# A change to a kernel

A Trainium2 kernel in raw Bass. Each change is traced through the code before it is run; then its result is given, and at the end why.

## The inputs

From the reference program:

~~~python
D_MODEL = 1024
BATCH = 1
SEQ = 256
DEPTH = 1
DEC_BATCH = 1
DEC_SEQ = 1024
PAST_LEN = 128
N_ATTN_HEADS = 8
N_KV_HEADS = 2
ATTN_HEAD_DIM = 64
WINDOW = 128
ATTN_BLOCK = 128
ROPE_THETA = 10000.0
N_GLA_HEADS = 4
GLA_KEY_DIM = 64
GLA_VALUE_DIM = 128
GLA_GATE_RANK = 16
GLA_GATE_NORMALIZER = 16.0
GLA_CHUNK = 64
D_FF = 2816
EPS = 1e-6
ATTN_Q = N_ATTN_HEADS * ATTN_HEAD_DIM
ATTN_KV = N_KV_HEADS * ATTN_HEAD_DIM
GLA_QK = N_GLA_HEADS * GLA_KEY_DIM
GLA_V = N_GLA_HEADS * GLA_VALUE_DIM
MIX_WIDTH = ATTN_Q + GLA_V
IN_SPLIT_OFFSETS = [ATTN_Q, ATTN_Q + ATTN_KV, ATTN_Q + 2 * ATTN_KV, ATTN_Q + 2 * ATTN_KV + GLA_QK, ATTN_Q + 2 * ATTN_KV + 2 * GLA_QK, ATTN_Q + 2 * ATTN_KV + 2 * GLA_QK + GLA_V, ATTN_Q + 2 * ATTN_KV + 2 * GLA_QK + 2 * GLA_V, ATTN_Q + 2 * ATTN_KV + 2 * GLA_QK + 2 * GLA_V + GLA_GATE_RANK]
IN_PROJ_WIDTH = ATTN_Q + 2 * ATTN_KV + 2 * GLA_QK + 2 * GLA_V + 2 * GLA_GATE_RANK
kernel_name = 'hymba_swa_gla_macaron_encoder'
def setup_inputs(seed: int = 0) -> dict:
    key = jax.random.key(seed)
    ks = jax.random.split(key, 24)
    f32 = jnp.float32
    def w(k, shape, fan_in):
        return jax.random.normal(k, shape, f32) * (fan_in ** -0.5)
    def gain(k, shape):
        return 1.0 + 0.01 * jax.random.normal(k, shape, f32)
    return {
        'x_prompt': jax.random.normal(ks[0], (BATCH, SEQ, D_MODEL), f32),
        'x_sample': jax.random.normal(ks[1], (DEC_BATCH, DEC_SEQ, D_MODEL), f32),
        'norm_ffn1': gain(ks[2], (DEPTH, D_MODEL)),
        'w_ffn1_gate': w(ks[3], (DEPTH, D_MODEL, D_FF), D_MODEL),
        'w_ffn1_up': w(ks[4], (DEPTH, D_MODEL, D_FF), D_MODEL),
        'w_ffn1_down': w(ks[5], (DEPTH, D_FF, D_MODEL), D_FF),
        'norm_mix': gain(ks[6], (DEPTH, D_MODEL)),
        'w_in': w(ks[7], (DEPTH, D_MODEL, IN_PROJ_WIDTH), D_MODEL),
        'attn_sink': 0.5 * jax.random.normal(ks[8], (DEPTH, N_ATTN_HEADS), f32),
        'w_gla_decay_fwd': w(ks[9], (DEPTH, GLA_GATE_RANK, GLA_QK), GLA_GATE_RANK),
        'b_gla_decay_fwd': 0.1 * jax.random.normal(ks[10], (DEPTH, GLA_QK), f32),
        'w_gla_decay_bwd': w(ks[11], (DEPTH, GLA_GATE_RANK, GLA_QK), GLA_GATE_RANK),
        'b_gla_decay_bwd': 0.1 * jax.random.normal(ks[12], (DEPTH, GLA_QK), f32),
        'gla_out_norm': gain(ks[13], (DEPTH, GLA_VALUE_DIM)),
        'w_out': w(ks[14], (DEPTH, MIX_WIDTH, D_MODEL), MIX_WIDTH),
        'norm_ffn2': gain(ks[15], (DEPTH, D_MODEL)),
        'w_ffn2_gate': w(ks[16], (DEPTH, D_MODEL, D_FF), D_MODEL),
        'w_ffn2_up': w(ks[17], (DEPTH, D_MODEL, D_FF), D_MODEL),
        'w_ffn2_down': w(ks[18], (DEPTH, D_FF, D_MODEL), D_FF),
        'norm_final': gain(ks[19], (D_MODEL,)),
    }
def setup_inputs(seed=0):
    import zlib
    import numpy as np
    out = dict(_drawn_inputs(seed))
    spreads = {}
    factors = {'norm_ffn1': 8.0,
     'norm_mix': 6.739,
     'attn_sink': 8.0,
     'b_gla_decay_fwd': 4.622,
     'b_gla_decay_bwd': 4.784,
     'gla_out_norm': 8.0,
     'norm_ffn2': 8.0,
     'norm_final': 5.676}
    for name, (base, spread) in spreads.items():
        noise = np.random.default_rng([zlib.crc32(name.encode()), seed]).standard_normal(out[name].shape)
        drawn = base * np.exp(spread * noise) if base else spread * noise
        out[name] = __import__('jax').numpy.asarray(drawn.astype(out[name].dtype))
    for name, factor in factors.items():
        out[name] = (out[name] * factor).astype(out[name].dtype)
    return out
~~~

## The kernel

This version passes the check below. Parts that the changes do not touch are left out, as marked.

~~~python
from contextlib import ExitStack
import concourse.bass as bass
import numpy as np
from concourse import mybir
F32 = mybir.dt.float32
F32R = mybir.dt.float32r
BF16 = mybir.dt.bfloat16
ALU = mybir.AluOpType
ACT = mybir.ActivationFunctionType
AX = mybir.AxisListType
P = 128
D_MODEL = 1024
KT = D_MODEL // P
SEQS = (256, 1024)
TOK = sum(SEQS)
TT = TOK // P
D_FF = 2816
GROUPS = D_FF // (2 * P)
CHUNKS = ((0, 512), (512, 512), (1024, 256))
NCH = len(CHUNKS)
# ... lines 21 to 23 left out
HEADS, KV, HD = 8, 2, 64
HPG = HEADS // KV
GLA_HEADS, DK, DV, RANK = 4, 64, 128, 16
GATE_NORM = 16.0
C = 64
SEQ_CHUNKS = tuple(s // C for s in SEQS)
ROW_AK = HEADS * HD
ROW_AV = ROW_AK + KV * HD
ROW_GQ = ROW_AV + KV * HD
ROW_GK = ROW_GQ + GLA_HEADS * DK
ROW_GV = ROW_GK + GLA_HEADS * DK
ROW_GG = ROW_GV + GLA_HEADS * DV
# ... lines 36 to 45 stand in the diff
def build(nc, x_prompt, x_sample, norm_ffn1, w_ffn1_gate, w_ffn1_up, w_ffn1_down, norm_mix, w_in, attn_sink,
          w_gla_decay_fwd, b_gla_decay_fwd, w_gla_decay_bwd, b_gla_decay_bwd, gla_out_norm, w_out, norm_ffn2,
# ... lines 48 to 50 left out
    with ctx:
        def sb(name, shape, dt=F32, scope=ctx):
            return scope.enter_context(nc.sbuf_tensor(name, shape, dt))
        def sem(name):
            return ctx.enter_context(nc.semaphore(name))
# ... lines 56 to 59 left out
        ident = sb("ident", [P, P])
        ident_bf = sb("ident_bf", [P, P], BF16)
# ... lines 62 to 68 stand in the diff
            hid_hi = sb("hid_hi", [P, 2, TOK], F32R, s)
            hid_lo = sb("hid_lo", [P, 2, TOK], F32R, s)
            scaled_g, scaled_u, silu, prod = ([sb(f"{n}{j}", [P, 512], scope=s) for j in range(2)]
                                              for n in ("scaled_g", "scaled_u", "silu", "prod"))
# ... lines 73 to 78 stand in the diff
            normed = [sb(f"normed{j}", [P, KT, P], scope=s) for j in range(2)]
        o_raw = sb("o_raw", [P, KT, TOK])
        with ExitStack() as s:
# ... lines 82 to 104 stand in the diff
            grs = [sb(f"grs{j}", [P, 512], scope=s) for j in range(3)]
        with ExitStack() as s:
# ... lines 107 to 109 left out
            kT = sb("kT", [HD, KV, TOK + 2 * P], scope=s)
            vN = sb("vN", [P, TT + 2, P], scope=s)
# ... lines 112 to 119 left out
            with ExitStack() as r:
                vT = sb("vT", [P, TOK], scope=r)
                k_sw = sb("k_sw", [HD, KV, TOK], scope=r)
                window_f = sb("window_f", [P, TT, 2, P], scope=r)
# ... lines 124 to 129 stand in the diff
        w_loaded = [sem(f"w_loaded{s}") for s in range(RAW)]
        w_hi_ready, w_lo_ready = sem("w_hi_ready"), sem("w_lo_ready")
        LO = RAW
        x_loaded = [sem(f"x_loaded{j}") for j in range(4)]
        x_turned, x_kept_act, x_kept_dve = sem("x_turned"), sem("x_kept_act"), sem("x_kept_dve")
        def named(prefix, names):
            return {k: sem(f"{prefix}_{k}") for k in names.split()}
        norm_names = "square sum mean sqrt rstd hi lo"
        N1, NM, N2, NF = (named(n, norm_names) for n in ("norm_ffn1", "norm_mix", "norm_ffn2", "norm_final"))
        ffn_names = "gate_used gu_done gate_rs up_rs silu prod hid_hi hid_lo dn_done dn_added"
        A1, A2 = named("ffn1", ffn_names), named("ffn2", ffn_names)
# ... lines 141 to 150 stand in the diff
                          "pT_act pT_dve pv o_nat oT o_kept")
        S_FREE, P_FREE, PT_FREE, ON_FREE, OT_FREE = 8, 4, 1, 2, 1
# ... lines 153 to 169 stand in the diff
            sp.dma_start(ident[:, :], c_ident).then_inc(ld_const, 16)
# ... lines 171 to 175 left out
            with nc.allow_non_contiguous_dma(reason="small parameter columns"):
# ... lines 177 to 185 stand in the diff
                sp.dma_start(w_raw[slot][:, :, 0:cols], src).then_inc(w_loaded[slot], 16)
            def ffn_units(base, wg, wu, wd, i):
# ... lines 188 to 196 left out
            for j, src in enumerate((col_unit(w_ffn1_gate, P), col_unit(w_ffn1_up, P),
                                     row_unit(w_ffn1_down, 0), row_unit(w_ffn1_down, P)), 2):
# ... lines 199 to 231 stand in the diff
            sp.wait_ge(gn["gated"], NCH * GLA_HEADS)
            ak = proj[ROW_AK:ROW_AK + KV * HD, :].rearrange("(g d) n -> d g n", d=HD)
            aq = proj[0:HEADS * HD, :].rearrange("(h d) n -> d h n", d=HD)
            halves = [(slice(a * HD // 2, (a + 1) * HD // 2), slice((1 - a) * HD // 2, (2 - a) * HD // 2)) for a in range(2)]
            sp.dma_start(kT[:, :, P:P + TOK], ak).then_inc(T["ld"], 16)
            for to, of in halves:
                sp.dma_start(k_sw[to, :, :], ak[of, :, :]).then_inc(T["ld"], 16)
# ... lines 239 to 264 left out
        def _(pool):
            pool.sem_inc(w_lo_ready, LO)
            def split_lo(unit, slot):
                pool.wait_ge(w_hi_ready, unit + 1)
                nc.gpsimd.tensor_tensor(w_lo[slot][:, :, :], w_raw[slot][:, :, :], w_hi[slot][:, :, :].bitcast(F32),
                                        ALU.subtract).then_inc(w_lo_ready, 1)
            early = U_OUT + RAW
            with pool.Fori(0, early // 3) as i:
                for j in range(3):
# ... lines 274 to 279 stand in the diff
                    b = 2 * i + p
                    cols = bass.ds(b * P, P)
                    pool.wait_ge(t_ld[p], 48 * i + 48)
                    nc.gpsimd.tensor_tensor(q_in[p][:, :, :], q_in[p][:, :, :],
                                            cos[:, cols].unsqueeze(1).to_broadcast([HD, HEADS, P]),
                                            ALU.mult).then_inc(T["qcos"], 1)
# ... lines 286 to 299 left out
        @block.scalar
# ... lines 301 to 306 stand in the diff
            def split_hi(unit, slot):
                uses = 16 * (unit // RAW + 1) if isinstance(unit, int) else unit
                act.wait_ge(w_loaded[slot], uses)
                nc.scalar.activation(w_hi[slot][:, :, :], w_raw[slot][:, :, :], ACT.Copy).then_inc(w_hi_ready, 1)
            def loads_of(base, per, i, j):
                return 16 * (base // RAW + j // RAW + 1) + 16 * (per // RAW) * i
            def gained_hi(N, gain, c, k):
                c0, n = CHUNKS[c]
                nc.scalar.activation(h_hi[:, k, c0:c0 + n], xT[:, k, c0:c0 + n], ACT.Copy,
                                     scale=gains[:, gain, k:k + 1]).then_inc(N["hi"], 1)
# ... lines 317 to 379 left out
            roots(N1)
# ... lines 381 to 429 stand in the diff
                nc.scalar.activation(gg[:, h, :], gg[:, h, :], ACT.Silu).then_inc(gn["silu"], 1)
            for h in range(GLA_HEADS):
                for c, (c0, n) in enumerate(CHUNKS):
                    r = NCH * h + c
                    if h:
                        act.wait_ge(gn["sum"], r - NCH + 1)
# ... lines 436 to 504 left out
        def _(dve):
# ... lines 506 to 576 left out
            def to_mix(c):
                for k in range(KT):
                    gained_lo(NM, 1, c, k, KT * c + k)
                if c:
                    mean(NM, c - 1, SUMS[c - 1])
            ffn(A1, N1, to_mix)
# ... lines 583 to 608 stand in the diff
                dve.wait_ge(G["log"], h + 1)
                v.tensor_tensor_scan(gla_b[fw, :], reset[fw, :], gla_z[fw, :], 0.0, ALU.mult, ALU.add
# ... lines 611 to 657 stand in the diff
                    dve.wait_ge(gn["sum"], NCH * h + c + 1)
                    v.tensor_scalar(grs[c][:, 0:n], ps[:, c, 0:n], 1.0 / DV, EPS, ALU.mult, ALU.add
                                    ).then_inc(gn["mean"], 1)
# ... lines 661 to 743 left out
            for c, (c0, n) in enumerate(CHUNKS):
                invert(NF, c)
                dve.wait_ge(NF["rstd"], c + 1)
                for t in range(c0 // P, (c0 + n) // P):
# ... lines 748 to 750 left out
                    for k in range(KT):
                        v.scalar_tensor_tensor(out=normed[t % 2][:, k, :], in0=xT[:, k, cols],
                                               scalar=gains[:, 3, k:k + 1], in1=rstd[:, cols],
                                               op0=ALU.mult, op1=ALU.mult).then_inc(y_scaled, 1)
        @block.tensor
        def _(pe):
            mm = nc.tensor.matmul
# ... lines 758 to 763 stand in the diff
                mm(out, hi, rhs_hi, start=first, stop=False)
                mm(out, hi, rhs_lo, start=False, stop=False)
                return mm(out, lo, rhs_hi, start=False, stop=last)
            def project(bank, c, wslot, width=P):
                c0, n = CHUNKS[c]
                for k in range(KT):
                    last = mm3(ps[0:width, bank, 0:n], wslot, k, h_hi[:, k, c0:c0 + n], h_lo[:, k, c0:c0 + n],
                               k == 0, k == KT - 1, width)
                return last
# ... lines 773 to 818 left out
            for c, (c0, n) in enumerate(CHUNKS):
# ... lines 820 to 830 left out
                if c:
# ... lines 832 to 898 stand in the diff
                for c, (c0, n) in enumerate(CHUNKS):
                    pe.wait_ge(gn["square"], NCH * h + c + 1)
                    if h:
                        pe.wait_ge(gn["mean"], NCH * (h - 1) + c + 1)
                    mm(ps[:, c, 0:n], ones[:, :], gsq[c][:, 0:n], start=True, stop=True).then_inc(gn["sum"], 1)
# ... lines 904 to 986 left out
def shape_constants():
    half = HD // 2
# ... lines 989 to 996 left out
    last = [SEQS[0] // P - 1, TT - 1]
# ... lines 998 to 1001 left out
    same = j // C == i // C
    masks = np.stack([same & (i >= j), same & (i < j)]).astype(np.float32)
    reset = np.ones((P, TOK), np.float32)
# ... lines 1005 to 1011 left out
def kernel(**inputs):
# ... lines 1013 to 1015 left out
    arrays, args = {}, []
    for name, a in [(n, inputs[n]) for n in _INS] + list(shape_constants().items()):
        a = np.ascontiguousarray(a)
        arrays[f"in_{name}"] = a
# ... lines 1020 to 1026 stand in the diff
~~~

## The check

Each version is built for the chip and then run in the instruction-level simulator with its race detector on. The run must end, and the outputs must be finite and agree with the reference within bounds. A version can fail by a data race, a semaphore race, a deadlock, NaN or inf, wrong values, a read of memory that it has not written, or a refusal by the build. The simulator fills memory that was never written with NaN and refuses most reads of bytes that still belong to an earlier tile.

## Change 1, to the kernel above

~~~diff
--- before.py
+++ after.py
@@ -36,10 +36,10 @@
 ROW_R = ROW_GG + GLA_HEADS * DV
 IN_W = ROW_R + 2 * RANK
 IN_TILES = IN_W // P
+ROW_E = IN_TILES * P
 RAW, SPLIT = 3, 3
 U_IN = 6 * GROUPS
-U_TAIL = U_IN + IN_TILES
-U_OUT = U_TAIL + 1
+U_OUT = U_IN + 1 + IN_TILES
 U_FFN2 = U_OUT + KT
 U_END = U_FFN2 + 6 * GROUPS
 NEG = -1e30
@@ -62,7 +62,6 @@
         ones = sb("ones", [P, P])
         gains = sb("gains", [P, 4, KT])
         gla_gain = sb("gla_gain", [P, 1])
-        decay_bias = sb("decay_bias", [P, GLA_HEADS])
         sinks = sb("sinks", [P, HEADS])
         neg_sinks = sb("neg_sinks", [P, HEADS])
         with ExitStack() as s:
@@ -73,6 +72,15 @@
         with ExitStack() as s:
             stage = [sb(f"stage{j}", [P, TOK], scope=s) for j in range(3)]
         with ExitStack() as s:
+            s.enter_context(nc.sbuf_tensor("under_stage", [P, 3, TOK], F32))
+            rT = sb("rT", [2 * RANK + 1, TOK], scope=s)
+            reset = sb("reset", [P, TOK], scope=s)
+            gla_z = sb("gla_z", [P, TOK], scope=s)
+            gla_t = sb("gla_t", [P, TOK], scope=s)
+            gla_b = sb("gla_b", [P, TOK], scope=s)
+        with ExitStack() as s:
+            gla_s = [sb(f"gla_s{j}", [P, DV, TOK // C], scope=s) for j in range(2)]
+        with ExitStack() as s:
             x_in = [sb(f"x_in{j}", [P, D_MODEL], scope=s) for j in range(4)]
         with ExitStack() as s:
             y_out = [sb(f"y_out{j}", [P, D_MODEL], scope=s) for j in range(2)]
@@ -82,23 +90,21 @@
             h_hi = sb("h_hi", [P, KT, TOK], F32R, s)
             h_lo = sb("h_lo", [P, KT, TOK], F32R, s)
             rstd = sb("rstd", [P, TOK], scope=s)
-            square = [sb(f"square{j}", [P, CHUNKS[j][1]], scope=s) for j in range(NCH)]
+            with ExitStack() as r:
+                square = [sb(f"square{j}", [P, CHUNKS[j][1]], scope=r) for j in range(NCH)]
+            w_dec = sb("w_dec", [2 * RANK + 1, P], scope=s)
         with ExitStack() as s:
             gq = [sb(f"gq{j}", [P, TOK], scope=s) for j in range(2)]
-            gk = [sb(f"gk{j}", [P, TOK], scope=s) for j in range(2)]
-            gvT = [sb(f"gvT{j}", [P, TOK], scope=s) for j in range(2)]
-            w_dec = [sb(f"w_dec{j}", [2 * RANK, P], scope=s) for j in range(2)]
-            gla_z = sb("gla_z", [P, TOK], scope=s)
-            gla_t = sb("gla_t", [P, TOK], scope=s)
-            gla_b = sb("gla_b", [P, TOK], scope=s)
-            gla_vn = sb("gla_vn", [P, TT, DV], scope=s)
+            e_fw = [sb(f"e_fw{j}", [P, TOK], scope=s) for j in range(2)]
+            k_in = [sb(f"k_in{j}", [P, TOK], scope=s) for j in range(2)]
+            k_out = [sb(f"k_out{j}", [P, TOK], scope=s) for j in range(2)]
+            gk = sb("gk", [P, TOK], scope=s)
+            gvT = sb("gvT", [P, TOK], scope=s)
+            gla_vn = [sb(f"gla_vn{j}", [P, TT, DV], scope=s) for j in range(2)]
             gla_kn = sb("gla_kn", [P, TT, P], scope=s)
-            gla_a = sb("gla_a", [P, TT, P], scope=s)
-            gla_dec = sb("gla_dec", [P, TOK // C], scope=s)
-            gla_s = sb("gla_s", [P, TOK // C + 2 * len(SEQS), DV], scope=s)
+            gla_a = [sb(f"gla_a{j}", [P, TT, P], scope=s) for j in range(2)]
+            gla_dec = sb("gla_dec", [P, DV, TOK // C], scope=s)
             masks = sb("masks", [P, 2, P], scope=s)
-            reset = sb("reset", [P, TOK], scope=s)
-            rT = sb("rT", [2 * RANK, TOK], scope=s)
         with ExitStack() as s:
             gg = sb("gg", [P, GLA_HEADS, TOK], scope=s)
             gsq = [sb(f"gsq{j}", [P, 512], scope=s) for j in range(3)]
@@ -124,6 +130,7 @@
         MX, NEGM, DSINK, SUM, ESINK, RDEN = range(6)
         ps = ctx.enter_context(nc.psum_tensor("ps", [P, 8, 512], F32))
         GU, DN = 0, 4
+        O_BANKS = (2, 3, 7)
         SUMS = (2, 3, 2)
         psf = ps[:, :, :].rearrange("p b n -> p (b n)")
         ld_const, const_bf, const_ones, const_neg = (sem(n) for n in ("ld_const", "const_bf", "const_ones", "const_neg"))
@@ -141,10 +148,11 @@
         GU_FREE, DN_USED, DN_FREE = 2, 1, 4
         in_done, in_moved = sem("in_done"), sem("in_moved")
         IN_USED, IN_FREE = 2 * NCH, NCH
+        GATE_FREE = NCH
         in_stored = [sem(f"in_stored{j}") for j in range(3)]
         o_hi, o_lo, out_done, out_added = (sem(n) for n in ("o_hi", "o_lo", "out_done", "out_added"))
-        G = named("gla", "ld_once zeroed gate z abs exp ln log scan eb enb qe edge diff es ks ke vT vN kT kN scores "
-                         "masked_f masked_b masked u state o o_kept")
+        G = named("gla", "zeroed ones w_ld ld_reset ld_masks gate z abs exp ln log scan eb enb diff es e_stored ld_k ld_v "
+                         "qe ks ke decay s_zeroed vT vN kT kN scores masked_f masked_b masked u u_fw u_bw state o o_kept")
         g_ld = [sem(f"gla_ld{j}") for j in range(2)]
         gn = named("gla_norm", "ld silu square sum mean sqrt rstd scaled gated")
         T = named("attn", "ld pads cosd sind keys vT vN window qcos qsin qrot s max negm dsink p es den rden turned "
@@ -153,17 +161,15 @@
         t_ld = [sem(f"attn_ld{j}") for j in range(2)]
         y_scaled, y_turned, y_kept = sem("y_scaled"), sem("y_turned"), sem("y_kept")
         y_stored = [sem(f"y_stored{j}") for j in range(2)]
-        N_CONST_LD = 9
+        N_CONST_LD = 7
         def col_unit(w, col, cols=P):
             return w[0].rearrange("(k p) n -> p k n", p=P)[:, :, bass.ds(col, cols)]
         def row_unit(w, row):
             return w[0][bass.ds(row, P), :].rearrange("p (k n) -> p k n", k=KT)
-        seq_slot = (0, SEQ_CHUNKS[0] + 2)
-        seq_chunk0 = (0, SEQ_CHUNKS[0])
-        def state_slot(n):
-            s = 0 if n < SEQ_CHUNKS[0] else 1
-            return seq_slot[s] + 1 + n - seq_chunk0[s]
-        u_col = (lambda n: (2 + n % 2) * 512 + n // 2 * P, lambda n: (4 + 2 * (n % 2)) * 512 + n // 2 * P)
+        def u_col(n):
+            return (2 + 3 * (n % 2)) * 512 + n // 2 * DV
+        first_chunks = (0, SEQ_CHUNKS[0])
+        last_chunks = (SEQ_CHUNKS[0] - 1, TOK // C - 1)
         block = ctx.enter_context(nc.Block())
         @block.sync
         def _(sp):
@@ -177,9 +183,6 @@
                 for n, g in enumerate((norm_ffn1[0], norm_mix[0], norm_ffn2[0], norm_final)):
                     sp.dma_start(gains[:, n, :], g.rearrange("(k p) -> p k", p=P)).then_inc(ld_const, 16)
                 sp.dma_start(gla_gain[:, :], gla_out_norm.rearrange("a p -> p a")).then_inc(ld_const, 16)
-                for half, b in enumerate((b_gla_decay_fwd, b_gla_decay_bwd)):
-                    sp.dma_start(decay_bias[half * DK:(half + 1) * DK, :],
-                                 b[0].rearrange("(h d) -> d h", d=DK)).then_inc(ld_const, 16)
             sp.dma_start(sinks[:, :], attn_sink[0:1, :].to_broadcast([P, HEADS])).then_inc(ld_const, 16)
             def load_unit(unit, slot, src, cols=P):
                 sp.wait_ge(w_lo_ready, unit + 1)
@@ -199,33 +202,45 @@
                 load_unit(j, j % RAW, src)
             with sp.Fori(1, GROUPS) as i:
                 ffn_units(0, w_ffn1_gate, w_ffn1_up, w_ffn1_down, i)
+            load_unit(U_IN, 0, col_unit(w_in, ROW_R, 2 * RANK), 2 * RANK)
             with sp.Fori(0, IN_TILES // 3) as i:
                 for j in range(3):
-                    load_unit(U_IN + 3 * i + j, j, col_unit(w_in, i * 3 * P + j * P))
-            load_unit(U_TAIL, U_TAIL % RAW, col_unit(w_in, IN_TILES * P, 2 * RANK), 2 * RANK)
+                    load_unit(U_IN + 1 + 3 * i + j, (1 + j) % RAW, col_unit(w_in, i * 3 * P + j * P))
             for u in range(U_OUT, U_OUT + RAW):
                 load_unit(u, u % RAW, col_unit(w_out, (u - U_OUT) * P))
             for j in range(3):
-                sp.wait_ge(in_stored[j], 16 + 16 * len(range(j, IN_TILES + 1, 3)))
+                sp.wait_ge(in_stored[j], 16 + 16 * IN_TILES // 3)
+            sp.wait_ge(G["e_stored"], 48 * (GLA_HEADS + 1))
             sp.wait_ge(in_done, IN_USED + NCH * (IN_TILES + 1))
-            sp.dma_start(rT[:, :], proj[ROW_R:ROW_R + 2 * RANK, :]).then_inc(G["ld_once"], 16)
-            sp.dma_start(reset[:, :], c_reset).then_inc(G["ld_once"], 16)
-            sp.dma_start(masks[:, :, :], c_gla_masks.rearrange("m p n -> p m n")).then_inc(G["ld_once"], 16)
-            sp.wait_ge(G["zeroed"], 6)
-            def gla_loads(h, p):
+            def gla_loads(h):
+                p = h % 2
                 for half in range(2):
                     rows = slice(half * DK, (half + 1) * DK)
                     sp.dma_start(gq[p][rows, :], proj[h * DK + ROW_GQ:(h + 1) * DK + ROW_GQ, :]).then_inc(g_ld[p], 16)
-                    sp.dma_start(gk[p][rows, :], proj[h * DK + ROW_GK:(h + 1) * DK + ROW_GK, :]).then_inc(g_ld[p], 16)
-                    wd = (w_gla_decay_fwd, w_gla_decay_bwd)[half]
-                    sp.dma_start(w_dec[p][half * RANK:(half + 1) * RANK, rows],
-                                 wd[0][:, h * DK:(h + 1) * DK]).then_inc(g_ld[p], 16)
-                sp.dma_start(gvT[p][:, :], proj[h * DV + ROW_GV:(h + 1) * DV + ROW_GV, :]).then_inc(g_ld[p], 16)
-            for h in range(GLA_HEADS):
-                if h >= 2:
-                    sp.wait_ge(G["o"], NCH * (h - 1))
-                    sp.wait_ge(G["ke"], h - 1)
-                gla_loads(h, h % 2)
+                for e, to in enumerate((e_fw, k_in, k_out)):
+                    row = ROW_E + (3 * h + e) * P
+                    sp.dma_start(to[p][:, :], proj[row:row + P, :]).then_inc(g_ld[p], 16)
+            def load_k(h):
+                for half in range(2):
+                    sp.dma_start(gk[half * DK:(half + 1) * DK, :], proj[h * DK + ROW_GK:(h + 1) * DK + ROW_GK, :]
+                                 ).then_inc(G["ld_k"], 16)
+            def load_v(h):
+                sp.dma_start(gvT[:, :], proj[h * DV + ROW_GV:(h + 1) * DV + ROW_GV, :]).then_inc(G["ld_v"], 16)
+            load_v(0)
+            load_k(0)
+            gla_loads(0)
+            sp.dma_start(masks[:, :, :], c_gla_masks.rearrange("m p n -> p m n")).then_inc(G["ld_masks"], 16)
+            gla_loads(1)
+            for h in range(1, GLA_HEADS):
+                sp.wait_ge(G["vT"], NCH * h)
+                load_v(h)
+                sp.wait_ge(G["ks"], h)
+                sp.wait_ge(G["ke"], h)
+                load_k(h)
+                if h + 1 < GLA_HEADS:
+                    sp.wait_ge(G["o"], NCH * h)
+                    sp.wait_ge(G["decay"], 4 * h)
+                    gla_loads(h + 1)
             sp.wait_ge(G["o"], NCH * GLA_HEADS)
             for h in range(GLA_HEADS):
                 sp.dma_start(gg[:, h, :], proj[ROW_GG + h * DV:ROW_GG + (h + 1) * DV, :]).then_inc(gn["ld"], 16)
@@ -274,6 +289,29 @@
                     split_lo(3 * i + j, j)
             for u in range(early // 3 * 3, early):
                 split_lo(u, u % 3)
+            for h in range(GLA_HEADS):
+                p = h % 2
+                pool.wait_ge(g_ld[p], 80 * (h // 2 + 1))
+                pool.wait_ge(G["ld_k"], 32 * (h + 1))
+                nc.gpsimd.tensor_tensor(k_out[p][:, :], gk[:, :], k_out[p][:, :], ALU.mult).then_inc(G["ks"], 1)
+                nc.gpsimd.tensor_tensor(k_in[p][:, :], gk[:, :], k_in[p][:, :], ALU.mult).then_inc(G["ke"], 1)
+                if h == 0:
+                    pool.wait_ge(G["s_zeroed"], 9)
+                else:
+                    pool.wait_ge(G["state"], 2 * h)
+                pool.wait_ge(G["ke"], h + 1)
+                for s, (a, b) in enumerate(zip(first_chunks, last_chunks)):
+                    n = b - a
+                    if s:
+                        pool.wait_ge(G["decay"], 4 * h + 2)
+                    nc.gpsimd.tensor_copy(gla_dec[0:DK, :, a + 1:b + 1],
+                                          e_fw[p][0:DK, a * C + C - 1:b * C:C].unsqueeze(1).to_broadcast([DK, DV, n])
+                                          ).then_inc(G["decay"], 1)
+                    pool.wait_ge(G["decay"], 4 * h + 2 * s + 1)
+                    nc.gpsimd.tensor_copy(gla_dec[DK:P, :, a:b],
+                                          e_fw[p][DK:P, (a + 1) * C:b * C + 1:C].unsqueeze(1).to_broadcast([DK, DV, n])
+                                          ).then_inc(G["decay"], 1)
+                pool.wait_ge(G["decay"], 4 * h + 4)
             pool.wait_ge(T["keys"], 1)
             with pool.Fori(0, TT // 2) as i:
                 for p in range(2):
@@ -301,6 +339,8 @@
         def _(act):
             for j in range(3):
                 act.sem_inc(in_stored[j], 16)
+            act.sem_inc(G["e_stored"], 48)
+            act.sem_inc(G["z"], GATE_FREE)
             act.sem_inc(T["p"], P_FREE)
             act.sem_inc(T["pT_act"], PT_FREE)
             act.sem_inc(T["o_kept"], OT_FREE)
@@ -381,49 +421,90 @@
             with act.Fori(0, GROUPS) as i:
                 ffn_body(A1, 0, i)
             ffn_end(A1, NM, 1)
-            def in_unit(i, j, v, tail=False):
-                act.wait_ge(in_done, IN_USED + NCH * v - NCH)
+            act.dma_start(reset[:, :], c_reset).then_inc(G["ld_reset"], 16)
+            act.wait_ge(G["zeroed"], 1)
+            def split_ahead(i, j, w):
+                act.wait_ge(in_done, IN_USED + NCH * w - NCH)
                 act.wait_ge(w_loaded[(j + 1) % RAW], loads_of(U_IN, 3, i, j + 1))
                 nc.scalar.activation(w_hi[(j + 1) % SPLIT][:, :, :], w_raw[(j + 1) % RAW][:, :, :],
                                      ACT.Copy).then_inc(w_hi_ready, 1)
-                act.wait_ge(in_moved, IN_FREE + NCH * v + NCH)
-                rows = 2 * RANK if tail else P
-                act.dma_start(proj[bass.ds(v * P, rows), :], stage[j][0:rows, :]).then_inc(in_stored[j], 16)
-            with act.Fori(0, IN_TILES // 3) as i:
-                for j in range(3):
-                    in_unit(i, j, 3 * i + j)
-            in_unit(IN_TILES // 3, 0, IN_TILES, tail=True)
-            act.wait_ge(in_done, IN_USED + NCH * IN_TILES)
-            split_hi(U_OUT + 1, (U_OUT + 1) % SPLIT)
-            act.wait_ge(in_done, IN_USED + NCH * (IN_TILES + 1))
-            split_hi(U_OUT + 2, (U_OUT + 2) % SPLIT)
-            for h in range(GLA_HEADS):
-                for c, (c0, n) in enumerate(CHUNKS):
-                    act.wait_ge(G["gate"], NCH * h + c + 1)
-                    nc.scalar.activation(gla_z[:, c0:c0 + n], ps[:, c, 0:n], ACT.Identity,
-                                         bias=decay_bias[:, h:h + 1]).then_inc(G["z"], 1)
-                act.wait_ge(G["z"], NCH * (h + 1))
+            def store(j, w):
+                act.wait_ge(in_moved, IN_FREE + NCH * w + NCH)
+                act.dma_start(proj[bass.ds((w - 1) * P, P), :], stage[j][:, :]).then_inc(in_stored[j], 16)
+            def load_decay(h):
+                act.wait_ge(G["gate"], NCH * h + NCH)
+                for half, (wd, bd) in enumerate(((w_gla_decay_fwd, b_gla_decay_fwd), (w_gla_decay_bwd, b_gla_decay_bwd))):
+                    act.dma_start(w_dec[2 * RANK:2 * RANK + 1, half * DK:(half + 1) * DK],
+                                  bd[:, bass.ds(h * DK, DK)]).then_inc(G["w_ld"], 16)
+                    act.dma_start(w_dec[half * RANK:(half + 1) * RANK, half * DK:(half + 1) * DK],
+                                  wd[0][:, bass.ds(h * DK, DK)]).then_inc(G["w_ld"], 16)
+            def log_gate(h):
+                act.wait_ge(G["e_stored"], 48 * h + 48)
+                for c, (c0, n) in enumerate(CHUNKS):
+                    act.wait_ge(G["gate"], NCH * h + NCH + c + 1)
+                    nc.scalar.activation(gla_z[:, c0:c0 + n], ps[:, c, 0:n], ACT.Copy).then_inc(G["z"], 1)
+                act.wait_ge(G["z"], GATE_FREE + NCH * h + NCH)
                 nc.scalar.activation(gla_t[:, :], gla_z[:, :], ACT.Abs).then_inc(G["abs"], 1)
                 act.wait_ge(G["abs"], h + 1)
                 nc.scalar.activation(gla_t[:, :], gla_t[:, :], ACT.Exp, scale=-1.0).then_inc(G["exp"], 1)
                 act.wait_ge(G["exp"], h + 1)
                 nc.scalar.activation(gla_t[:, :], gla_t[:, :], ACT.Ln, bias=1.0).then_inc(G["ln"], 1)
-                for c, (c0, n) in enumerate(CHUNKS):
-                    act.wait_ge(G["vT"], NCH * h + c + 1)
-                    nc.scalar.copy(gla_vn[:, c0 // P:(c0 + n) // P, :],
-                                   ps[:, 4 + c, 0:n].rearrange("p (t d) -> p t d", d=DV)).then_inc(G["vN"], 1)
-                act.wait_ge(G["scan"], 2 * (h + 1))
+            def decays(h):
+                act.wait_ge(G["scan"], 2 * h + 2)
                 nc.scalar.activation(gla_t[:, :], gla_b[:, :], ACT.Exp, scale=1.0 / GATE_NORM).then_inc(G["eb"], 1)
-                nc.scalar.activation(gla_z[:, :], gla_b[:, :], ACT.Exp, scale=-1.0 / GATE_NORM).then_inc(G["enb"], 1)
-                act.wait_ge(G["diff"], 2 * (h + 1))
-                nc.scalar.activation(gla_t[:, :], gla_t[:, :], ACT.Exp, scale=1.0 / GATE_NORM).then_inc(G["es"], 1)
-                for c, (c0, n) in enumerate(CHUNKS):
-                    act.wait_ge(G["kT"], NCH * h + c + 1)
-                    nc.scalar.copy(gla_kn[:, c0 // P:(c0 + n) // P, :],
-                                   ps[:, 4 + c, 0:n].rearrange("p (t d) -> p t d", d=P)).then_inc(G["kN"], 1)
+                act.wait_ge(G["diff"], 2 * h + 2)
+                nc.scalar.activation(gla_z[:, :], gla_z[:, :], ACT.Exp, scale=1.0 / GATE_NORM).then_inc(G["es"], 1)
+                act.wait_ge(G["eb"], h + 1)
+                nc.scalar.activation(gla_b[:, :], gla_b[:, :], ACT.Exp, scale=-1.0 / GATE_NORM).then_inc(G["enb"], 1)
+                act.wait_ge(G["enb"], h + 1)
+                act.wait_ge(G["es"], h + 1)
+                for e, decay in enumerate((gla_t, gla_b, gla_z)):
+                    act.dma_start(proj[bass.ds(h * 3 * P + (ROW_E + e * P), P), :], decay[:, :]
+                                  ).then_inc(G["e_stored"], 16)
+            split_ahead(0, 0, 0)
+            with act.Fori(0, GLA_HEADS) as i:
+                load_decay(i)
+                split_ahead(i, 1, 3 * i + 1)
+                store(0, 3 * i + 1)
+                split_ahead(i, 2, 3 * i + 2)
+                log_gate(i)
+                store(1, 3 * i + 2)
+                split_ahead(i, 3, 3 * i + 3)
+                decays(i)
+                store(2, 3 * i + 3)
+            with act.Fori(GLA_HEADS, IN_TILES // 3) as i:
+                for j in range(3):
+                    split_ahead(i, j + 1, 3 * i + (j + 1))
+                    store(j, 3 * i + (j + 1))
+            act.wait_ge(in_done, IN_USED + NCH * IN_TILES)
+            split_hi(U_OUT + 1, (U_OUT + 1) % SPLIT)
+            act.wait_ge(in_done, IN_USED + NCH * (IN_TILES + 1))
+            split_hi(U_OUT + 2, (U_OUT + 2) % SPLIT)
+            def turned(h, name, done, to):
+                for c, (c0, n) in enumerate(CHUNKS):
+                    act.wait_ge(G[name], NCH * h + c + 1)
+                    nc.scalar.copy(to[:, c0 // P:(c0 + n) // P, :],
+                                   ps[:, 4 + c, 0:n].rearrange("p (t d) -> p t d", d=P)).then_inc(G[done], 1)
+            turned(0, "vT", "vN", gla_vn[0])
+            turned(0, "kT", "kN", gla_kn)
+            act.wait_ge(G["s_zeroed"], 9)
+            for h in range(GLA_HEADS):
+                if h >= 2:
+                    act.wait_ge(G["o"], NCH * (h - 1))
+                act.wait_ge(G["u"], h + 1)
+                for start, parity in ((0, 0), (1, 1)):
+                    for a, b in zip(first_chunks, last_chunks):
+                        n = len(range(a + start, b, 2))
+                        col = u_col(a + start)
+                        nc.scalar.copy(gla_s[h % 2][0:DK, :, a + start + 1:b + 1:2],
+                                       psf[0:DK, col:col + n * DV].rearrange("p (n d) -> p d n", d=DV)
+                                       ).then_inc(G["u_fw"], 1)
+                if h + 1 < GLA_HEADS:
+                    turned(h + 1, "vT", "vN", gla_vn[(h + 1) % 2])
+                    turned(h + 1, "kT", "kN", gla_kn)
                 for c, (c0, n) in enumerate(CHUNKS):
                     act.wait_ge(G["o"], NCH * h + c + 1)
-                    nc.scalar.copy(o_raw[:, 4 + h, c0:c0 + n], ps[:, 2 + c % 2, 0:n]).then_inc(G["o_kept"], 1)
+                    nc.scalar.copy(o_raw[:, 4 + h, c0:c0 + n], ps[:, O_BANKS[c], 0:n]).then_inc(G["o_kept"], 1)
             act.wait_ge(G["o_kept"], NCH * GLA_HEADS)
             act.wait_ge(gn["ld"], 16 * GLA_HEADS)
             for h in range(GLA_HEADS):
@@ -583,26 +664,23 @@
             mean(NM, NCH - 1, SUMS[NCH - 1])
             for c in range(NCH):
                 invert(NM, c)
-            def in_unit(i, j, vv, rows=P):
+            dve.wait_ge(NM["sum"], KT * NCH)
+            v.memset(w_dec[:, :], 0.0).then_inc(G["zeroed"], 1)
+            dve.wait_ge(A1["dn_done"], DN_USED + 24 * GROUPS)
+            v.memset(rT[2 * RANK:2 * RANK + 1, :], 1.0).then_inc(G["ones"], 1)
+            for c, (c0, n) in enumerate(CHUNKS):
+                dve.wait_ge(in_done, IN_USED + c + 1)
+                dve.wait_ge(NM["rstd"], c + 1)
+                v.tensor_tensor(rT[0:2 * RANK, c0:c0 + n], rstd[0:2 * RANK, c0:c0 + n], ps[0:2 * RANK, 4 + c, 0:n], ALU.mult
+                                ).then_inc(in_moved, 1)
+            def in_unit(i, j, w):
                 dve.wait_ge(in_stored[j], 16 + 16 * i)
                 for c, (c0, n) in enumerate(CHUNKS):
-                    dve.wait_ge(in_done, IN_USED + NCH * vv + c + 1)
-                    dve.wait_ge(NM["rstd"], c + 1)
-                    v.tensor_tensor(stage[j][0:rows, c0:c0 + n], rstd[0:rows, c0:c0 + n], ps[0:rows, 4 + c, 0:n],
+                    dve.wait_ge(in_done, IN_USED + NCH * w + c + 1)
+                    v.tensor_tensor(stage[j][:, c0:c0 + n], rstd[:, c0:c0 + n], ps[:, 4 + c, 0:n],
                                     ALU.mult).then_inc(in_moved, 1)
-            with dve.Fori(0, IN_TILES // 3) as i:
-                for j in range(3):
-                    in_unit(i, j, 3 * i + j)
-            in_unit(IN_TILES // 3, 0, IN_TILES, 2 * RANK)
-            for p in range(2):
-                v.memset(w_dec[p][:, :], 0.0).then_inc(G["zeroed"], 1)
-            for s, n in enumerate(SEQ_CHUNKS):
-                v.memset(gla_s[0:DK, seq_slot[s] + 1, :], 0.0).then_inc(G["zeroed"], 1)
-                v.memset(gla_s[DK:P, seq_slot[s] + n, :], 0.0).then_inc(G["zeroed"], 1)
-            dve.wait_ge(G["ld_once"], 48)
             fw, bw = slice(0, DK), slice(DK, P)
-            for h in range(GLA_HEADS):
-                p = h % 2
+            def cumulate(h):
                 dve.wait_ge(G["ln"], h + 1)
                 v.scalar_tensor_tensor(out=gla_z[:, :], in0=gla_z[:, :], scalar=0.0, in1=gla_t[:, :],
                                        op0=ALU.min, op1=ALU.subtract).then_inc(G["log"], 1)
@@ -611,47 +689,74 @@
                                      ).then_inc(G["scan"], 1)
                 v.tensor_tensor_scan(gla_b[bw, ::-1], reset[bw, ::-1], gla_z[bw, ::-1], 0.0, ALU.mult, ALU.add
                                      ).then_inc(G["scan"], 1)
-                dve.wait_ge(G["eb"], h + 1)
-                v.scalar_tensor_tensor(out=gq[p][:, :], in0=gq[p][:, :], scalar=DK ** -0.5, in1=gla_t[:, :],
-                                       op0=ALU.mult, op1=ALU.mult).then_inc(G["qe"], 1)
-                v.tensor_copy(gla_dec[fw, :], gla_t[fw, C - 1:TOK:C]).then_inc(G["edge"], 1)
-                v.tensor_copy(gla_dec[bw, :], gla_t[bw, 0:TOK:C]).then_inc(G["edge"], 1)
-                dve.wait_ge(G["qe"], h + 1)
-                dve.wait_ge(G["edge"], 2 * (h + 1))
+                dve.wait_ge(G["scan"], 2 * h + 2)
                 for rows, edge in ((fw, C - 1), (bw, 0)):
                     bc = gla_b[rows, :].rearrange("p (n c) -> p n c", c=C)
-                    v.tensor_tensor(gla_t[rows, :].rearrange("p (n c) -> p n c", c=C),
+                    v.tensor_tensor(gla_z[rows, :].rearrange("p (n c) -> p n c", c=C),
                                     bc[:, :, edge:edge + 1].to_broadcast([DK, TOK // C, C]), bc,
                                     ALU.subtract).then_inc(G["diff"], 1)
-                dve.wait_ge(G["es"], h + 1)
-                v.tensor_tensor(gla_t[:, :], gk[p][:, :], gla_t[:, :], ALU.mult).then_inc(G["ks"], 1)
-                dve.wait_ge(G["enb"], h + 1)
-                v.tensor_tensor(gla_z[:, :], gk[p][:, :], gla_z[:, :], ALU.mult).then_inc(G["ke"], 1)
+            dve.wait_ge(G["ld_reset"], 16)
+            with dve.Fori(0, GLA_HEADS) as i:
+                in_unit(i, 0, 3 * i + 1)
+                in_unit(i, 1, 3 * i + 2)
+                cumulate(i)
+                in_unit(i, 2, 3 * i + 3)
+            with dve.Fori(GLA_HEADS, IN_TILES // 3) as i:
+                for j in range(3):
+                    in_unit(i, j, 3 * i + (j + 1))
+            for j in range(3):
+                dve.wait_ge(in_stored[j], 16 + 16 * IN_TILES // 3)
+            dve.wait_ge(in_done, IN_USED + NCH * (IN_TILES + 1))
+            for a, b in zip(first_chunks, last_chunks):
+                for t in gla_s:
+                    v.memset(t[fw, :, a:a + 1], 0.0).then_inc(G["s_zeroed"], 1)
+                    v.memset(t[bw, :, b:b + 1], 0.0).then_inc(G["s_zeroed"], 1)
+            v.memset(gla_dec[:, :, :], 0.0).then_inc(G["s_zeroed"], 1)
+            dve.wait_ge(G["ld_masks"], 16)
+            def query(h):
+                p = h % 2
+                dve.wait_ge(g_ld[p], 80 * (h // 2 + 1))
+                v.scalar_tensor_tensor(out=gq[p][:, :], in0=gq[p][:, :], scalar=DK ** -0.5, in1=e_fw[p][:, :],
+                                       op0=ALU.mult, op1=ALU.mult).then_inc(G["qe"], 1)
+            def mask(h):
+                a = gla_a[h % 2]
                 for c, (c0, n) in enumerate(CHUNKS):
                     t0, t1 = c0 // P, (c0 + n) // P
                     dve.wait_ge(G["scores"], NCH * h + c + 1)
-                    back = gla_b[:, c0:c0 + n].rearrange("p (t i) -> p t i", i=P)
-                    for d, out, name in ((0, gla_a[:, t0:t1, :], "masked_f"), (1, back, "masked_b")):
+                    back = ps[:, 1, 0:n].rearrange("p (t i) -> p t i", i=P)
+                    for d, out, name in ((0, a[:, t0:t1, :], "masked_f"), (1, back, "masked_b")):
                         v.tensor_tensor(out, ps[:, d, 0:n].rearrange("p (t i) -> p t i", i=P),
                                         masks[:, d:d + 1, :].to_broadcast([P, t1 - t0, P]), ALU.mult
                                         ).then_inc(G[name], 1)
                     dve.wait_ge(G["masked_f"], NCH * h + c + 1)
                     dve.wait_ge(G["masked_b"], NCH * h + c + 1)
-                    v.tensor_tensor(gla_a[:, t0:t1, :], gla_a[:, t0:t1, :], back, ALU.add).then_inc(G["masked"], 1)
-                dve.wait_ge(G["edge"], 2 * (h + 1))
-                done = 2 * (TOK // C) * h
-                for s, n_chunks in enumerate(SEQ_CHUNKS):
-                    dve.wait_ge(G["u"], 2 * h + s + 1)
-                    for n in range(n_chunks):
-                        for rows, m, to in ((fw, n, 1), (bw, n_chunks - 1 - n, -1)):
-                            if done >= 2 + 2 * (TOK // C) * h:
-                                dve.wait_ge(G["state"], done - 1)
-                            slot, uc = seq_slot[s] + 1 + m, u_col[s](m)
-                            v.scalar_tensor_tensor(
-                                out=gla_s[rows, slot + to, :], in0=gla_s[rows, slot, :],
-                                scalar=gla_dec[rows, seq_chunk0[s] + m:seq_chunk0[s] + m + 1],
-                                in1=psf[rows, uc:uc + DV], op0=ALU.mult, op1=ALU.add).then_inc(G["state"], 1)
-                            done += 1
+                    v.tensor_tensor(a[:, t0:t1, :], a[:, t0:t1, :], back, ALU.add).then_inc(G["masked"], 1)
+            query(0)
+            mask(0)
+            for h in range(GLA_HEADS):
+                s = gla_s[h % 2]
+                if h + 1 < GLA_HEADS:
+                    query(h + 1)
+                if h >= 2:
+                    dve.wait_ge(G["o"], NCH * (h - 1))
+                dve.wait_ge(G["u"], h + 1)
+                for start in range(2):
+                    for a, b in zip(first_chunks, last_chunks):
+                        n0 = a + 1 + start
+                        n = len(range(n0, b + 1, 2))
+                        col = u_col(n0)
+                        v.tensor_copy(s[bw, :, n0 - 1:b:2], psf[bw, col:col + n * DV].rearrange("p (n d) -> p d n", d=DV)
+                                      ).then_inc(G["u_bw"], 1)
+                dve.wait_ge(G["decay"], 4 * h + 4)
+                dve.wait_ge(G["u_bw"], 4 * h + 4)
+                flat, dec = s[:, :, :].rearrange("p d n -> p (d n)"), gla_dec[:, :, :].rearrange("p d n -> p (d n)")
+                v.tensor_tensor_scan(flat[bw, ::-1], dec[bw, ::-1], flat[bw, ::-1], 0.0, ALU.mult, ALU.add
+                                     ).then_inc(G["state"], 1)
+                dve.wait_ge(G["u_fw"], 4 * h + 4)
+                v.tensor_tensor_scan(flat[fw, :], dec[fw, :], flat[fw, :], 0.0, ALU.mult, ALU.add
+                                     ).then_inc(G["state"], 1)
+                if h + 1 < GLA_HEADS:
+                    mask(h + 1)
             dve.wait_ge(gn["silu"], GLA_HEADS)
             for h in range(GLA_HEADS):
                 for c, (c0, n) in enumerate(CHUNKS):
@@ -758,6 +863,7 @@
             for A in (A1, A2):
                 pe.sem_inc(A["dn_done"], DN_USED)
             pe.sem_inc(in_done, IN_USED)
+            pe.sem_inc(G["gate"], NCH)
             pe.sem_inc(T["s"], S_FREE)
             def mm3(out, wslot, wk, rhs_hi, rhs_lo, first, last, width=P):
                 hi, lo = w_hi[wslot][:, wk, 0:width], w_lo[wslot][:, wk, 0:width]
@@ -832,67 +938,82 @@
                     sums(N1, c - 1, SUMS[c - 1])
             sums(N1, NCH - 1, SUMS[NCH - 1])
             ffn(A1, N1, 0, NM)
-            def in_unit(j, vv, width=P):
-                pe.wait_ge(w_lo_ready, LO + U_IN + vv + 1)
+            def in_unit(slot, w, width=P):
+                pe.wait_ge(w_lo_ready, LO + U_IN + w + 1)
                 for c in range(NCH):
                     h_ready(NM, c)
-                    pe.wait_ge(in_moved, NCH * vv + c + 1)
-                    project(4 + c, c, j, width).then_inc(in_done, 1)
-            with pe.Fori(0, IN_TILES // 3) as i:
+                    pe.wait_ge(in_moved, NCH * w + c + 1)
+                    project(4 + c, c, slot, width).then_inc(in_done, 1)
+            def gates(h):
+                pe.wait_ge(G["w_ld"], 64 * h + 64)
+                pe.wait_ge(G["z"], NCH * h + GATE_FREE)
+                for c, (c0, n) in enumerate(CHUNKS):
+                    mm(ps[:, c, 0:n], w_dec[:, :], rT[:, c0:c0 + n], start=True, stop=True).then_inc(G["gate"], 1)
+            in_unit(0, 0, 2 * RANK)
+            pe.wait_ge(in_moved, IN_FREE + NCH)
+            pe.wait_ge(G["ones"], 1)
+            pe.wait_ge(NM["mean"], NCH)
+            with pe.Fori(0, GLA_HEADS) as i:
+                in_unit(1, 3 * i + 1)
+                gates(i)
+                in_unit(2, 3 * i + 2)
+                in_unit(0, 3 * i + 3)
+            with pe.Fori(GLA_HEADS, IN_TILES // 3) as i:
                 for j in range(3):
-                    in_unit(j, 3 * i + j)
-            in_unit(0, IN_TILES, 2 * RANK)
-            pe.wait_ge(G["ld_once"], 48)
+                    in_unit((1 + j) % 3, 3 * i + (j + 1))
             pe.wait_ge(in_moved, IN_FREE + NCH * (IN_TILES + 1))
-            for h in range(GLA_HEADS):
-                p = h % 2
-                pe.wait_ge(g_ld[p], 16 * 7 * (h // 2 + 1))
-                if h:
-                    pe.wait_ge(G["o_kept"], NCH * h)
-                for c, (c0, n) in enumerate(CHUNKS):
-                    mm(ps[:, c, 0:n], w_dec[p][:, :], rT[:, c0:c0 + n], start=True, stop=True).then_inc(G["gate"], 1)
-                for c, (c0, n) in enumerate(CHUNKS):
+            def turn(h, name, done, before, x):
+                for c, (c0, n) in enumerate(CHUNKS):
+                    if before:
+                        pe.wait_ge(G[before], NCH * h + c + 1)
                     for t in range(c0 // P, (c0 + n) // P):
                         last = nc.tensor.transpose(ps[:, 4 + c, t * P - c0:(t + 1) * P - c0],
-                                                   gvT[p][:, t * P:(t + 1) * P], ident[:, :])
-                    last.then_inc(G["vT"], 1)
+                                                   x[:, t * P:(t + 1) * P], ident[:, :])
+                    last.then_inc(G[name], 1)
+            def prepare(h):
+                p = h % 2
+                pe.wait_ge(G["ld_v"], 16 * (h + 1))
+                if h:
+                    pe.wait_ge(G["u_fw"], 4 * h)
+                    pe.wait_ge(G["u_bw"], 4 * h)
+                turn(h, "vT", "vN", None, gvT)
+                pe.wait_ge(G["ks"], h + 1)
+                turn(h, "kT", "kN", "vN", k_out[p])
                 pe.wait_ge(G["qe"], h + 1)
-                pe.wait_ge(G["vN"], NCH * (h + 1))
-                pe.wait_ge(G["ks"], h + 1)
-                for c, (c0, n) in enumerate(CHUNKS):
-                    for t in range(c0 // P, (c0 + n) // P):
-                        last = nc.tensor.transpose(ps[:, 4 + c, t * P - c0:(t + 1) * P - c0],
-                                                   gla_t[:, t * P:(t + 1) * P], ident[:, :])
-                    last.then_inc(G["kT"], 1)
                 pe.wait_ge(G["ke"], h + 1)
                 for c, (c0, n) in enumerate(CHUNKS):
-                    if c:
-                        pe.wait_ge(G["masked_b"], NCH * h + c)
+                    if NCH * h + c:
+                        pe.wait_ge(G["masked"], NCH * h + c)
                     for t in range(c0 // P, (c0 + n) // P):
                         for d in range(2):
                             rows = slice(d * DK, (d + 1) * DK)
-                            last = mm(ps[:, d, t * P - c0:(t + 1) * P - c0], gla_z[rows, t * P:(t + 1) * P],
+                            last = mm(ps[:, d, t * P - c0:(t + 1) * P - c0], k_in[p][rows, t * P:(t + 1) * P],
                                       gq[p][rows, t * P:(t + 1) * P], start=True, stop=True)
                     last.then_inc(G["scores"], 1)
+            prepare(0)
+            for h in range(GLA_HEADS):
+                p = h % 2
                 pe.wait_ge(G["kN"], NCH * (h + 1))
-                for s, n_chunks in enumerate(SEQ_CHUNKS):
-                    for m in range(n_chunks):
-                        n = seq_chunk0[s] + m
-                        rows = slice(n % 2 * C, n % 2 * C + C)
-                        last = mm(psf[:, u_col[s](m):u_col[s](m) + DV], gla_kn[rows, n // 2, :], gla_vn[rows, n // 2, :],
+                if h:
+                    pe.wait_ge(G["o_kept"], NCH * h)
+                for parity in range(2):
+                    for n in range(parity, TOK // C, 2):
+                        rows = slice(parity * C, parity * C + C)
+                        last = mm(psf[:, u_col(n):u_col(n) + DV], gla_kn[rows, n // 2, :], gla_vn[p][rows, n // 2, :],
                                   start=True, stop=True)
-                    last.then_inc(G["u"], 1)
+                last.then_inc(G["u"], 1)
+                if h + 1 < GLA_HEADS:
+                    prepare(h + 1)
                 pe.wait_ge(G["masked"], NCH * (h + 1))
-                pe.wait_ge(G["state"], 2 * (TOK // C) * (h + 1))
-                for c, (c0, n) in enumerate(CHUNKS):
-                    if c == 2:
-                        pe.wait_ge(G["o_kept"], NCH * h + 1)
+                pe.wait_ge(G["state"], 2 * (h + 1))
+                pe.wait_ge(G["u_fw"], 4 * (h + 1))
+                for c, (c0, n) in enumerate(CHUNKS):
                     for t in range(c0 // P, (c0 + n) // P):
-                        o = ps[:, 2 + c % 2, t * P - c0:(t + 1) * P - c0]
-                        mm(o, gla_vn[:, t, :], gla_a[:, t, :], start=True, stop=False)
+                        o = ps[:, O_BANKS[c], t * P - c0:(t + 1) * P - c0]
+                        mm(o, gla_vn[p][:, t, :], gla_a[p][:, t, :], start=True, stop=False)
                         for e in range(2):
                             m = 2 * t + e
-                            last = mm(o[:, e * C:(e + 1) * C], gla_s[:, state_slot(m), :],
+                            last = mm(o[:, e * C:(e + 1) * C], gla_s[p][:, :, m],
                                       gq[p][:, m * C:(m + 1) * C], start=False, stop=(e == 1))
                     last.then_inc(G["o"], 1)
             for h in range(GLA_HEADS):
@@ -1020,7 +1141,7 @@
         args.append(nc.dram_tensor(f"in_{name}", a.shape, mybir.dt.from_np(a.dtype), kind="ExternalInput").ap())
     for n, s in enumerate(SEQS):
         args.append(nc.dram_tensor(f"out_{n}", (1, s, D_MODEL), F32, kind="ExternalOutput").ap())
-    args.append(nc.dram_tensor("proj", (IN_W, TOK), F32, kind="Internal").ap())
+    args.append(nc.dram_tensor("proj", (ROW_E + 3 * GLA_HEADS * P, TOK), F32, kind="Internal").ap())
     build(nc, *args)
     r = run_bass_kernel_spmd(nc, [arrays], core_ids=[0])
     return tuple(r.results[0][f"out_{n}"] for n in range(2))
~~~

### Trace

1. The diff, hunk by hunk.
- Constants: `ROW_E` = 18·128 = 2304; the 32-column rank unit becomes unit 66 and `U_OUT` = 66+1+18 = 85.
- SBUF: `decay_bias` goes. `rT`, `reset`, `gla_z`, `gla_t`, `gla_b` move above a reserved stage area. `gla_s` becomes two [P, DV, 20] tiles and `w_dec` shares the `square` bytes. `e_fw`, `k_in`, `k_out`, `gla_vn`, `gla_a` are doubled.
- PSUM: `O_BANKS` = 2, 3, 7; `u_col` puts even chunks from bank 2 and odd ones from bank 5.
- Semaphores: `GATE_FREE`, many `G` names; `N_CONST_LD` 7.
- SP: loads split by reader. Pool: `ks`, `ke`, decay tiles. ACT: gates and decays inside the projection loop. DVE: `cumulate`, memsets, `query`, `mask`, scans. PE: `gates`, `prepare`, u, o. DRAM: `proj` grows.

2. Space. Do the overlays fit? Stage is 3·5120 = 15360 bytes; five 5120-byte tiles bring it to 40960, exactly `o_raw`'s 8·5120. `gla_s` is 2·10240 = 20480 and covers stage plus `rT`. The other region has h_hi+h_lo+rstd = 87040, then `square` 5120 with `w_dec` (512) inside. The GLA scope sums to 40960+10240+10240+5120+10240+10240+1024 = 88064, below the 92160 already used. No growth there.

3. Weight slots. Unit 66 uses slot 0; `load_unit(U_IN + 1 + 3 * i + j, (1 + j) % RAW` gives unit 67 slot 1. For w = 0, 1, 2, `split_ahead` splits relative units 1, 2, 3 after `IN_USED + NCH * w - NCH`; from w = 2 on this shows that unit w-2 has left the slot. At the last trip, i=5, w=18: relative 19 = unit 85, slot 1, and `loads_of` = 16·(22+1+1)+80 = 464 = 16·(85//3+1). Then 86 and 87 wait for units 83 and 84. Pool splits 88 units. Counts agree.

4. Constant loads: two bias DMAs removed, 9 to 7. The bias now comes through row 32 of `w_dec` against `rT`'s row of ones. `ones` is waited for by PE, the off-diagonal blocks are zeroed before ACT's loads, and the row starts at partition 32, a quadrant start. Values match the old bias add.

5. Does the early `w_dec` memset hit a live `square`? It waits `NM["sum"], KT * NCH` = 24. The `square` tiles must be reused over the k, which fits a signal per k; that code is left out. The `rT` bytes lie in `hid_lo`; the memset waits `DN_USED + 24 * GROUPS`, after PE's last reads. The reset DMA covers the `scaled_g`/`scaled_u` area and follows `ffn_end(A1, NM, 1)`; its waits are left out, but its NM input depends on the finished xT, hence on the last down products.

6. Gate loop, h=0. PE adds 3 to `gate`, ACT adds 3 to `z`. `load_decay(0)` waits gate 3; its four DMAs bring `w_ld` to 64. PE waits 64 and z 3, writes banks 0 to 2, gate 6. ACT copies at 4, 5, 6; z 6. At h=3 PE waits w_ld 256, z 12; ACT waits gate 13 to 15. The next load waits for the previous gates, so partial DMA counts cannot mix. Banks 0 to 2 against the old sums: `NM["mean"], NCH` closes bank 2.

7. Could this loop lock? PE unit 3i+1, gates, 3i+2, 3i+3. ACT splits 3i+2 before storing 3i+1, splits 3i+3 before `log_gate`, and DVE moves 3i+2 before it waits for `ln`. ACT's later `scan` wait is served by `cumulate`, which needs nothing after it. Store 2 waits for the move after `cumulate`. No cycle.

8. Scratch reuse: `diff` overwrites `gla_z` only after `scan` 2h+2; ACT overwrites `gla_b` after `diff` and `eb`. The stores wait `enb` and `es`. `log_gate(h)` waits `e_stored` 48h+48, so the earlier DMA reads have landed; SP's total is 240 = 48+4·48. Rows begin at 2304, past the last projection store at (18-1)·128+127 = 2303.

9. Buffer handover. `gla_s` memsets wait `in_stored` 112 = 16+96 and all of `in_done`, behind every gate matmul in PE order. The skill page "TensorE: Matmul & The Clock Gate" states that matmuls start and complete in order. The masks DMA lands on `w_dec`'s bytes; SP has waited the same `in_done` total. Both are ordered.

10. u columns: n=18 gives 2·512+9·128 = 2176 to 2304, inside bank 4; n=19 gives 3712 to 3840 in bank 7. Parity 0 rows 0-63 write banks 2-4, parity 1 rows 64-127 write 5-7, so different row tiles never share a bank. ACT reads partitions 0-63 while DVE reads 64-127 of one bank: the skill page "PSUM — Partial Sum Buffer" lets different quadrants be accessed together.

11. State scan indices. First chunks 0, 4; last 3, 19. Forward, sequence 1, start 0: chunks 4..18, eight, to columns 5..19; start 1: 5..17, seven, to 6..18. Backward: 5..19 to 4..18, then 6..18 to 5..17. Forward decay column n holds the edge of chunk n-1; backward column n-1 holds element 0 of chunk n. Columns 0 and 4 forward, 3 and 19 backward keep zero decay and zero data, so neither the sequence nor the next d leaks in. `s_zeroed` is 8+1 = 9. In-place scan operands start in one quadrant.

12. PSUM turns. `prepare(h+1)` waits `u_fw` and `u_bw` 4(h+1) before banks 4-6. kT follows `vN` per chunk; u waits `kN` and `o_kept`; o waits `state`, `u_fw`. Scores for chunk c wait for the previous `masked`, which also ends the reads of `back`, now in bank 1. Its add has just one PSUM input.

13. Head loop progress. `o(0)` needs `prepare(1)`, fed by initial `gla_loads(1)`, `load_v(1)` after vT 3, `load_k(1)` after ks, ke 1. Pool's ks, ke for head 1 need no `o`. Query 2 needs `gla_loads(2)`, which needs o 3 and decay 4; both come before it. Head 3 repeats with o 6, decay 8. Does `mask(h+1)` overwrite a `gla_a` still read? It waits `scores` issued after o(h-1), so no. `gla_kn` is rewritten after `u` h+1, `gla_vn` after the vT that follows o(h-1). Pool rewrites `gla_dec` after `state` 2h, and waits between its own copies.

14. Tail: `gg` loads after `o` 12. ACT's `o_kept` total precedes `silu`, hence the norm's bank 2 use. `o_raw` rows 4-7 start at 20480, where `gla_s` ends.

15. Weighing: no fault is left. The riskiest new access is the write of `gla_s` over stage and `rT`, closed by `dve.wait_ge(in_done, IN_USED + NCH * (IN_TILES + 1))` with the `in_stored` waits. What remains open is the unseen count of `NM["sum"]` and the waits inside `ffn_end`. The forecast is a pass.

Verdict before the run: it passes the check (chance of passing: 83 in 100).

### Result

The version passed the check.

## Why change 1 passed

A near version failed with a data race:

~~~text
RaceCondition: Serialization hazard (Pool instruction with Q7 core 4 reading SBUF partitions 64-79 then Pool instruction with Q7 core 0 reading SBUF partitions 64-79): the earlier instruction is Pool instruction #123 and engine Pool is only synchronized with Pool instructions through #118 when the current instruction issues; two Q7 cores both reading, or both writing, the same 16 SBUF partitions at the same time can corrupt data and hang the Pool engine (seen on trn2 hardware). Make the Pool engine wait for the earlier instruction's completion before it issues the current one.
Earlier instruction:
[cut]
~~~

From that version to this one:

~~~diff
--- before.py
+++ after.py
@@ -168,5 +168,5 @@
             return w[0][bass.ds(row, P), :].rearrange("p (k n) -> p k n", k=KT)
         def u_col(n):
-            return 3 * 512 + (n % 2 * (TOK // P) + n // 2) * DV
+            return (2 + 3 * (n % 2)) * 512 + n // 2 * DV
         first_chunks = (0, SEQ_CHUNKS[0])
         last_chunks = (SEQ_CHUNKS[0] - 1, TOK // C - 1)
@@ -300,12 +300,17 @@
                 else:
                     pool.wait_ge(G["state"], 2 * h)
-                for a, b in zip(first_chunks, last_chunks):
+                pool.wait_ge(G["ke"], h + 1)
+                for s, (a, b) in enumerate(zip(first_chunks, last_chunks)):
                     n = b - a
+                    if s:
+                        pool.wait_ge(G["decay"], 4 * h + 2)
                     nc.gpsimd.tensor_copy(gla_dec[0:DK, :, a + 1:b + 1],
                                           e_fw[p][0:DK, a * C + C - 1:b * C:C].unsqueeze(1).to_broadcast([DK, DV, n])
                                           ).then_inc(G["decay"], 1)
+                    pool.wait_ge(G["decay"], 4 * h + 2 * s + 1)
                     nc.gpsimd.tensor_copy(gla_dec[DK:P, :, a:b],
                                           e_fw[p][DK:P, (a + 1) * C:b * C + 1:C].unsqueeze(1).to_broadcast([DK, DV, n])
                                           ).then_inc(G["decay"], 1)
+                pool.wait_ge(G["decay"], 4 * h + 4)
             pool.wait_ge(T["keys"], 1)
             with pool.Fori(0, TT // 2) as i:
~~~

The change gives Pool work on two partition layouts. `ks` and `ke` read `gk[:, :]` from partition 0, so core 4 serves partitions 64-79. The copies into `gla_dec[DK:P, :, a:b]` start at partition 64, so core 0 serves 64-79. The message states the deciding rule: two Q7 cores must not both read the same 16 partitions at once. The GPSIMD skill page adds that consecutive Pool instructions are no barrier.

`pool.wait_ge(G["ke"], h + 1)` separates the two layouts before the first copy. `pool.wait_ge(G["decay"], 4 * h + 4)` separates the last copy from the next head's full-width work. The near version lacks both waits, and its message names core 4 reading 64-79, then core 0 reading them. The pair is likely a full-width multiply, then the first backward copy. `G["state"]` or `G["s_zeroed"]` does not wait for `ke`.

The other differing hunk changes `u_col`. The near form puts even chunks at columns 1536-2815 and odd ones at 2816-4095, so both row tiles write bank 5. The PSUM skill page forbids that when they overlap. This message does not show it.

On a chip. No chip run of this version is shown, and a pass in the simulator leaves that open.

The trace in hindsight. The forecast was right, but its reasons missed the risk that the near version exposed. Step 13 notes that Pool "waits between its own copies", which is true, yet it names neither `G["ke"]` nor the final wait on `4 * h + 4`, and never maps Q7 cores to partitions 64-127. Step 15 ranks the `gla_s` overlay as riskiest instead. Step 10 does close the row-tile hazard: even chunks end at column 2304 in bank 4, and odd ones start at 2560 in bank 5. Step 5 rested on the unseen count of `NM["sum"]` and on left-out waits in `ffn_end`; the pass settles those doubts for the simulator only.

To carry over. When work moves to Pool, map each operand's partitions to Q7 cores from its own start partition, and look for a completion wait wherever a full-width instruction and one starting at partition 64 meet, in both directions.
